# A change to a kernel

A Trainium2 kernel in Tile. Each change is traced through the code before it is run; then its result is given, and at the end why.

## The inputs

From the reference program:

~~~python
D_MODEL = 1024
BATCH = 1
SEQ = 512
DEPTH = 1
GRID_W = 64
CTX_LEN = 256
N_ADA = 6
DIFF_HEADS = 8
DIFF_DH = 64
Q_W = 2 * DIFF_HEADS * DIFF_DH
K_W = 2 * DIFF_HEADS * DIFF_DH
V_W = DIFF_HEADS * 2 * DIFF_DH
ATTN_OUT = V_W
Q_BLK = 128
ROPE_BASE = 10000.0
SGU_CHUNK = 128
SGU_GROUPS = 8
SGU_W = 1024
SGU_GROUP_W = SGU_W // SGU_GROUPS
Z_W = 2 * SGU_W
GATE_W = 2 * D_MODEL
IN_W = Q_W + K_W + V_W + Z_W + GATE_W
PEER_HEADS = 8
PEER_N_KEYS = 128
PEER_N_EXPERTS = PEER_N_KEYS * PEER_N_KEYS
PEER_TOPK = 16
PEER_PK_DIM = 128
PEER_Q_DIM = 2 * PEER_PK_DIM
PEER_BLK = 128
RMS_EPS = 1e-6
kernel_name = 'hybrid_diffattn_sgu_peer_dit_layer'
_drawn_inputs = setup_inputs
def setup_inputs(seed: int = 0) -> dict:
    key = jax.random.key(seed)
    ks = jax.random.split(key, 28)
    D = D_MODEL
    def nrm(k, shape, scale):
        return jax.random.normal(k, shape, jnp.float32) * scale
    return {
        'x': nrm(ks[0], (BATCH, SEQ, D), 1.0),
        'c': nrm(ks[1], (BATCH, D), 1.0),
        'ctx': nrm(ks[2], (BATCH, CTX_LEN, D), 1.0),
        'c_ctx': nrm(ks[3], (D,), 1.0),
        'w_ada': nrm(ks[4], (DEPTH, D, N_ADA * D), 0.2 * D ** -0.5),
        'b_ada': nrm(ks[5], (DEPTH, N_ADA * D), 0.02),
        'g_pre_mix': 1.0 + nrm(ks[6], (DEPTH, D), 0.02),
        'g_post_mix': 1.0 + nrm(ks[7], (DEPTH, D), 0.02),
        'g_pre_ffn': 1.0 + nrm(ks[8], (DEPTH, D), 0.02),
        'g_post_ffn': 1.0 + nrm(ks[9], (DEPTH, D), 0.02),
        'w_in': nrm(ks[10], (DEPTH, D, IN_W), D ** -0.5),
        'b_gate': nrm(ks[11], (DEPTH, GATE_W), 0.02),
        'lambda_q1': nrm(ks[12], (DEPTH, DIFF_DH), 0.1),
        'lambda_k1': nrm(ks[13], (DEPTH, DIFF_DH), 0.1),
        'lambda_q2': nrm(ks[14], (DEPTH, DIFF_DH), 0.1),
        'lambda_k2': nrm(ks[15], (DEPTH, DIFF_DH), 0.1),
        'subln_g': 1.0 + nrm(ks[16], (DEPTH, 2 * DIFF_DH), 0.02),
        'sgu_ln_g': 1.0 + nrm(ks[17], (DEPTH, SGU_W), 0.02),
        'sgu_ln_b': nrm(ks[18], (DEPTH, SGU_W), 0.02),
        'sgu_w': nrm(ks[19], (DEPTH, SGU_GROUPS, SGU_CHUNK, SGU_CHUNK), SGU_CHUNK ** -0.5),
        'sgu_b': 1.0 + nrm(ks[20], (DEPTH, SGU_GROUPS, SGU_CHUNK), 0.02),
        'w_branch_attn': nrm(ks[21], (DEPTH, ATTN_OUT, D), ATTN_OUT ** -0.5),
        'w_branch_sgu': nrm(ks[22], (DEPTH, SGU_W, D), SGU_W ** -0.5),
        'w_out': nrm(ks[23], (DEPTH, D, D), D ** -0.5),
        'peer_w_query': nrm(ks[24], (DEPTH, D, PEER_HEADS * PEER_Q_DIM), D ** -0.5),
        'peer_sub_keys': nrm(ks[25], (DEPTH, 2, PEER_N_KEYS, PEER_PK_DIM), PEER_PK_DIM ** -0.5),
        'peer_u': nrm(ks[26], (DEPTH, PEER_N_EXPERTS, D), D ** -0.5),
        'peer_v': nrm(ks[27], (DEPTH, PEER_N_EXPERTS, D), D ** -0.5),
    }
def setup_inputs(seed=0):
    import zlib
    import numpy as np
    out = dict(_drawn_inputs(seed))
    spreads = {}
    factors = {'g_pre_mix': 6.108,
     'g_post_mix': 7.556,
     'g_pre_ffn': 2.878,
     'g_post_ffn': 8.0,
     'b_gate': 8.0,
     'lambda_q1': 4.827,
     'lambda_k1': 2.951,
     'lambda_q2': 8.0,
     'lambda_k2': 4.675,
     'subln_g': 8.0,
     'sgu_ln_g': 8.0,
     'sgu_ln_b': 8.0,
     'sgu_b': 8.0}
    for name, (base, spread) in spreads.items():
        noise = np.random.default_rng([zlib.crc32(name.encode()), seed]).standard_normal(out[name].shape)
        drawn = base * np.exp(spread * noise) if base else spread * noise
        out[name] = __import__('jax').numpy.asarray(drawn.astype(out[name].dtype))
    for name, factor in factors.items():
        out[name] = (out[name] * factor).astype(out[name].dtype)
    return out
~~~

## The kernel

This version passes the check below. Parts that the changes do not touch are left out, as marked.

~~~python
import math
from collections import deque
from contextlib import ExitStack
import numpy as np
import concourse.bacc as bacc
import concourse.bass as bass
import concourse.tile as tile
from concourse import mybir
from concourse.bass_utils import run_bass_kernel_spmd
from concourse.masks import make_identity
F32 = mybir.dt.float32
F32R = mybir.dt.float32r
BF16 = mybir.dt.bfloat16
I32 = mybir.dt.int32
U32 = mybir.dt.uint32
AF = mybir.ActivationFunctionType
ALU = mybir.AluOpType
AX = mybir.AxisListType
PSUM = bass.MemoryType.PSUM
DRAM = bass.MemoryType.DRAM
P = 128
D = 1024
T = 512
NX = 256
NC_ = 8
NT = 4
GRID_W = 64
TOPK = 16
NH = 8
EPS = 1e-6
LAM_INIT = 0.8 - 0.6 * math.exp(0.0)
NEG = -3.0e38
C_GPM, C_GPOM, C_GPF, C_GPOF, C_ADA, C_GATE, C_SUB = 0, 8, 16, 24, 32, 80, 96
N_COLS = 97
R_C, R_CC, R_LNG, R_LNB, R_SB, R_LAM = 0, 1024, 2048, 3072, 4096, 5120
N_ROWS = 5376
IDX_V, IDX_K, IDX_Q, IDX_ZU, IDX_ZV = 0, 8, 16, 24, 32
IDX_GS, IDX_BS, IDX_GA, IDX_BA, IDX_OUT, IDX_QRY = 40, 48, 56, 64, 72, 80
N_W = 96
NA = 1
NB = NT - NA
TB = NB * P
AHEAD = 3
GCH = 8
NBLK = 128
SPILL = 74
def body(ctx, nc, tc, a, out):
    cp = ctx.enter_context(tc.tile_pool(name="cp", bufs=1))
    sm = ctx.enter_context(tc.tile_pool(name="sm", bufs=4))
    dp = ctx.enter_context(tc.tile_pool(name="dp", bufs=1, space=DRAM))
    wp = ctx.enter_context(tc.tile_pool(name="wp", bufs=3))
    fs = ctx.enter_context(ExitStack())
    fp = fs.enter_context(tc.tile_pool(name="fp", bufs=1))
    hs = ExitStack()
    hp_ = hs.enter_context(tc.tile_pool(name="hp", bufs=1))
    ident = cp.tile([P, P], F32, name="ident")
    make_identity(nc, ident)
    ones = cp.tile([P, P], F32, name="ones")
    nc.vector.memset(ones, 1.0)
    mhalf = cp.tile([P, 1], F32, name="mhalf")
    nc.vector.memset(mhalf, -0.5)
    cols = cp.tile([P, N_COLS], F32, name="cols")
    nc.sync.dma_start(cols, a["cols"])
    xnew_d = dp.tile([NT, P, D], F32, name="xnew_d")
    gS_d = dp.tile([SPILL, P, TB], F32, name="gS_d")
    G_d = dp.tile([NBLK // GCH, P, TB, GCH], F32, name="G_d")
    def rsqrt(o, x, scale, eps):
        n = o.shape[-1]
        nc.vector.tensor_scalar(o, x, scale, eps, op0=ALU.mult, op1=ALU.add)
        nc.gpsimd.tensor_tensor(o, o, mhalf.to_broadcast([P, n]), op=ALU.pow)
    def bcast_row(dst, off, n):
        nc.sync.dma_start(dst, a["rows"][:, off:off + n].to_broadcast([P, n]))
    U_START, U_QRY = (2, 0), ((1, 3), (1, 3))
    n_ahead = SPILL + AHEAD
    EARLY = 4
    plains = [IDX_ZU + g for g in range(EARLY, 8)] + [IDX_GS + n for n in range(5)] + [IDX_GA + n for n in range(4, 8)]
    def plan():
        for i in range(8):
            yield "w", IDX_V + i
        for g in range(EARLY):
            yield "w", IDX_ZU + g
        for i in range(8):
            yield "w2", IDX_V + i
        more = iter(plains)
        for j in range(NH):
            yield "w", IDX_Q + j
            yield "w", IDX_K + j
            if j:
                yield "w", next(more)
        for n in more:
            yield "w", n
        for i in range(8):
            yield "w", IDX_ZV + i
            yield "a", 16 + 2 * i
            yield "a", 17 + 2 * i
        for n in range(5, 8):
            yield "w", IDX_GS + n
        for n in range(4):
            yield "w", IDX_GA + n
        for n in range(8):
            yield "w", IDX_BS + n
            yield "a", 32 + n
        for n in range(8):
            yield "w", IDX_BA + n
            yield "a", 40 + n
        for i in range(8):
            yield "w", IDX_OUT + i
        us = iter(range(n_ahead))
        for k, kind in enumerate(("q", "w")):
            for _ in range(U_START[k]):
                yield "u", next(us)
            for i in range(16):
                yield kind, IDX_QRY + i
                if i % 4 in U_QRY[k]:
                    yield "u", next(us)
        for b in us:
            yield "u", b
        for b in range(NBLK):
            if b >= SPILL and b + AHEAD < NBLK:
                yield "u", b + AHEAD
            yield "v", b
    order = list(plan())
    place = {k: i for i, k in enumerate(order)}
    assert len(place) == len(order)
    on_pool = ({("w", IDX_K + i) for i in range(16)}
               | {("w", IDX_QRY + i) for i in range(16)} | {("q", IDX_QRY + i) for i in range(0, 16, 2)})
    dest, ready, raws = {}, {}, {}
    lows, hold = deque(), [False]
    RAWS, SPLITS = 4, 3
    state = {"load": 0, "split": 0}
    def w_load(i):
        kind, n = order[i]
        src = {"w": lambda: a["w"][n], "w2": lambda: a["w"][n], "q": lambda: a["w"][n], "a": lambda: a["wada"][n], "u": lambda: a["uT"][n],
               "v": lambda: a["uv"][n * P:(n + 1) * P, D:]}[kind]()
        r = wp.tile([P, D], F32, name="w_raw", tag="w_raw", bufs=RAWS)
        nc.sync.dma_start(r, src)
        raws[i] = r
    def w_split(i):
# ... lines 139 to 144 left out
        else:
            hi = wp.tile([P, D], F32R, name="w_hi", tag="w_hi", bufs=3)
            lo = wp.tile([P, D], F32R, name="w_lo", tag="w_lo", bufs=3)
# ... lines 148 to 152 left out
    def w_low(upto=None):
        while lows and (upto is None or lows[0][0] <= upto):
            i, lo, r, hi = lows.popleft()
            eng = nc.gpsimd if order[i] in on_pool else nc.vector
            eng.tensor_tensor(lo, r, hi.bitcast(F32), op=ALU.subtract)
    def w_ahead(loads, splits):
        while state["load"] < min(loads, len(order)):
            w_load(state["load"])
            state["load"] += 1
        while state["split"] < min(splits, len(order)):
            w_split(state["split"])
            state["split"] += 1
    def w_get(kind, n, splits=SPLITS):
        i = place[kind, n]
        w_ahead(i + RAWS, i + splits)
        w_low(i)
        return ready.pop(i)
    def mm3(ps, lh, ll, rh, rl, first, last):
        nc.tensor.matmul(ps, lh, rh, start=first, stop=False)
        nc.tensor.matmul(ps, lh, rl, start=False, stop=False)
        nc.tensor.matmul(ps, ll, rh, start=False, stop=last)
    hT = [hp_.tile([P, NC_, T], F32R, name=f"hT{k}") for k in range(2)]
    vnat = fp.tile([P, 6, D], F32, name="vnat", tag="big_a")
    zu_d = dp.tile([8, P, T], F32, name="zu_d")
    gs_d = dp.tile([5, P, T], F32, name="gs_d")
    ga_d = dp.tile([8, P, T], F32, name="ga_d")
    rc_d = dp.tile([1, NX], F32, name="rc_d")
    rows_d = dp.tile([4, D], F32, name="rows_d")
    mod = cp.tile([P, 2, 48], F32, name="mod")
    sil = [fp.tile([P, D], F32, name="sil0")]
    att = ExitStack()
    ap_ = att.enter_context(tc.tile_pool(name="attn1", bufs=1))
    hcT = [ap_.tile([P, NC_, NX], F32R, name=f"hcT{k}") for k in range(2)]
    ET = mybir.EngineType
    by_hand = {ET.Pool, ET.DVE, ET.Activation, ET.PE}
    with tc.manual_schedule(engines=by_hand), tc.tile_pool(name="st0", bufs=1) as s0, tc.tile_pool(name="st0w", bufs=4) as s0w:
        xT = s0.tile([P, NC_, T], F32, name="xT")
        cT = s0.tile([P, NC_, NX], F32, name="cT")
        for c in range(0, NC_, 2):
            nc.sync.dma_start(xT[:, c:c + 2], a["xT"][:, c:c + 2])
        sil.append(s0.tile([P, D], F32, name="sil1"))
        bcast_row(sil[0], R_C, D)
        sca = s0.tile([P, 2, 8], F32, name="sca")
        rb = [s0.tile([P, n], F32, name=f"rb{n}") for n in (T, NX)]
        ws, cn = {}, []
        def ada_load(c, k):
            for i in (8 + c, c):
                ws[k, i] = s0w.tile([P, D], F32, name="ada_w", bufs=8)
                nc.sync.dma_start(ws[k, i], a["wada"][i])
# ... lines 202 to 207 left out
        def dots(c, k, parts=(0, 1)):
            for i in [(8 + c, c)[p] for p in parts]:
                junk = s0w.tile([P, D], BF16, name="ada_j", bufs=1)
                nc.vector.scalar_tensor_tensor(junk, ws.pop((k, i)), 1.0, sil[k], op0=ALU.mult, op1=ALU.mult,
                                               accum_out=mod[:, k, i:i + 1])
            if parts == (0,):
                return
            both = mod[:, k, c:16:8]
            nc.vector.tensor_tensor(both, both, cols[:, C_ADA + c:C_ADA + 16:8], op=ALU.add)
            nc.vector.scalar_tensor_tensor(sca[:, k, c:c + 1], mod[:, k, 8 + c:9 + c], 1.0, cols[:, C_GPM + c:C_GPM + c + 1],
                                           op0=ALU.add, op1=ALU.mult)
        def modulate(c, k):
            src, dst = ((xT, hT), (cT, hcT))[k]
            nc.vector.scalar_tensor_tensor(src[:, c], src[:, c], sca[:, k, c:c + 1], rb[k], op0=ALU.mult, op1=ALU.mult)
            nc.scalar.activation(dst[0][:, c], src[:, c], AF.Identity, bias=mod[:, k, c:c + 1])
        def modulate_low(c, k):
            src, dst = ((xT, hT), (cT, hcT))[k]
            nc.vector.scalar_tensor_tensor(dst[1][:, c], src[:, c], mod[:, k, c:c + 1], dst[0][:, c].bitcast(F32),
                                           op0=ALU.add, op1=ALU.subtract)
        with tc.tile_pool(name="ps0", bufs=1, space=PSUM) as ps0:
            ssq = rb[0]
            for c in range(NC_):
# ... lines 230 to 232 left out
                sq = s0w.tile([P, T], F32, name="sq", bufs=3)
                nc.scalar.activation(sq, xT[:, c], AF.Square)
                nc.vector.tensor_tensor(ssq, ssq, sq, op=ALU.add)
            pss = ps0.tile([P, NT], F32, name="pss")
# ... lines 237 to 239 left out
            rx = s0.tile([P, NT], F32, name="rx")
# ... lines 241 to 244 left out
            pr = ps0.tile([P, T], F32, name="prb")
# ... lines 246 to 255 left out
        for i in range(2):
            cn.append(vnat[:, NT + i])
            nc.sync.dma_start(cn[i], a["ctx"][i])
        def ctx_norm():
            rc = s0.tile([P, 2], F32, name="rc")
            for i in range(2):
                nc.scalar.activation(cn[i], cn[i], AF.Square, accum_out=rc[:, i:i + 1])
            rsqrt(rc, rc, 1.0 / D, EPS)
            nc.sync.dma_start(rc_d.rearrange("o (i p) -> p (o i)", p=P), rc)
        with tc.tile_pool(name="psv", bufs=1, space=PSUM) as psv:
            def v_part(kind, src, tiles, row0, ahead):
                pv = [psv.tile([P, 512], F32, name=f"pv{i}") for i in range(2 * tiles)]
                for c in range(NC_):
                    wh, wl = w_get(kind, IDX_V + c)
                    ahead(c)
                    for half in range(2):
                        r = slice(half * 512, half * 512 + 512)
                        for i in range(tiles):
# ... lines 274 to 276 left out
                            if c == NC_ - 1:
                                d = vnat[:, row0 + i, r]
                                if i % 2:
                                    nc.scalar.activation(d, p, AF.Copy)
                                else:
                                    nc.vector.tensor_copy(d, p)
            def ahead_x(c):
# ... lines 284 to 289 left out
                if c + 1 < NC_:
                    modulate(c + 1, 0)
                    w_low()
                    modulate_low(c + 1, 0)
                else:
                    w_low()
                if c + 2 < NC_:
# ... lines 297 to 304 left out
            def chain_ctx(c):
                if c + 2 < NC_:
                    ada_load(c + 2, 1)
                if c + 1 < NC_:
                    dots(c + 1, 1)
                modulate(c, 1)
                modulate_low(c, 1)
            def early(g):
                wh, wl = w_get("w", IDX_ZU + g)
                w_low()
                ps = psv.tile([P, 512], F32, name=f"pv{4 + g % 4}")
                for c in range(NC_):
                    w = slice(c * P, c * P + P)
                    mm3(ps, wh[:, w], wl[:, w], hT[0][:, c], hT[1][:, c], c == 0, c == NC_ - 1)
                chain_ctx(g)
                o = s0w.tile([P, T], F32, name="sq", bufs=3)
                nc.scalar.activation(o, ps, AF.Copy)
                nc.sync.dma_start(zu_d[g], o)
            def ahead_ctx(c):
                w_low()
                if c + EARLY < NC_:
                    chain_ctx(c + EARLY)
# ... lines 327 to 332 left out
    onat = fp.tile([P, NT, D], F32, name="onat", tag="big_b")
    with att, tc.tile_pool(name="at1", bufs=1) as a1, tc.tile_pool(name="at2", bufs=2) as a2, \
            tc.tile_pool(name="pss", bufs=1, space=PSUM) as pss, \
            tc.tile_pool(name="psp", bufs=2, space=PSUM) as psp, tc.tile_pool(name="psb", bufs=1, space=PSUM) as psb:
        lamr = a1.tile([P, 256], F32, name="lamr")
        bcast_row(lamr, R_LAM, 256)
        ld = a1.tile([P, 64], F32, name="ld")
        le = a1.tile([P, 2], F32, name="le")
# ... lines 341 to 344 left out
        nlam = a1.tile([P, 1], F32, name="nlam")
        nc.vector.tensor_tensor(nlam, le[:, 1:2], le[:, 0:1], op=ALU.subtract)
        nc.vector.tensor_scalar_add(nlam, nlam, -LAM_INIT)
        ropeC = a1.tile([P, T], F32, name="ropeC")
        nc.sync.dma_start(ropeC, a["rope"][0])
        ropeS = a1.tile([P, T], F32, name="ropeS")
        nc.sync.dma_start(ropeS, a["rope"][1])
        ENG_QR = nc.gpsimd
        ENG_KR = nc.vector
        ENG_QL = nc.gpsimd
        ENG_KL = nc.vector
# ... lines 356 to 358 left out
        def hi_lo(hi, lo, src, eng=nc.vector):
            nc.scalar.activation(hi, src, AF.Copy)
            eng.tensor_tensor(lo, src, hi.bitcast(F32), op=ALU.subtract)
        def proj(j):
            ks[j] = a2.tile([P, 2, 2, T + NX], F32R, name="ks")
            for part in (2, 0, 1):
                if part != 1:
                    wh, wl = w_get("w", (IDX_K, None, IDX_Q)[part] + j)
                src, n = (hcT, NX) if part == 1 else (hT, T)
                ps = psp.tile([P, 512], F32, name="ps_proj")
                for c in range(NC_):
# ... lines 370 to 377 left out
                raw = a2.tile([P, T], F32, name="rp_raw")
                nc.scalar.activation(raw, ps, AF.Copy)
                sw = a2.tile([P, T], F32, name="rp_sw", bufs=1)
                nc.vector.stream_shuffle(sw, raw, [(k + 16) % 32 for k in range(32)])
                (ENG_QR if part else ENG_KR).tensor_tensor(raw, raw, ropeC, op=ALU.mult)
                nc.vector.tensor_tensor(sw, sw, ropeS, op=ALU.mult)
                nc.vector.tensor_tensor(raw, raw, sw, op=ALU.add)
                raws_[j, part] = raw
                yield n / T
        def parts(j, part, ps):
# ... lines 388 to 398 left out
            qs[j] = a2.tile([P, 2, T], F32R, name="qs")
            ql = a2.tile([P, T], F32R, name="ql", bufs=1)
# ... lines 401 to 404 left out
        def plain(w, dst):
            wh, wl = w_get("w", w)
            ps = psp.tile([P, 512], F32, name="ps_proj")
            for c in range(NC_):
                w = slice(c * P, c * P + P)
                mm3(ps, wh[:, w], wl[:, w], hT[0][:, c], hT[1][:, c], c == 0, c == NC_ - 1)
            o = a2.tile([P, T], F32, name="plain")
            nc.scalar.activation(o, ps, AF.Copy)
            nc.sync.dma_start(dst, o)
        places = [zu_d[g] for g in range(EARLY, 8)] + [gs_d[n] for n in range(5)] + [ga_d[n] for n in range(4, 8)]
        more = iter(zip(plains, places))
        def scores(j, t):
            ps = pss.tile([P, 2, T + NX], F32, name="ps_s")
# ... lines 418 to 423 left out
            mx = sm.tile([P, 2], F32, name="mx")
            nc.vector.reduce_max(mx, ps, axis=AX.X)
            nc.vector.tensor_scalar_mul(mx, mx, -0.125)
            E = a2.tile([P, 2, T + NX], F32, name="E")
            z = sm.tile([P, 2], F32, name="z", bufs=10)
# ... lines 429 to 431 left out
            rz = sm.tile([P, 2], F32, name="rz", bufs=10)
            nc.vector.reciprocal(rz, z)
            w = sm.tile([P, 1], F32, name="wz")
# ... lines 435 to 438 left out
        def av_t(j, t, E, rz):
            pt = psb.tile([P, 6, P], F32, name="ps_t", bufs=1)
            for k in range(6):
                nc.tensor.transpose(pt[:, k], E[:, 0, k * P:k * P + P], ident)
            aT = a2.tile([P, 6, P], F32, name="aT")
            nc.scalar.activation(aT[:, 0:3], pt[:, 0:3], AF.Copy)
            nc.vector.tensor_copy(aT[:, 3:6], pt[:, 3:6])
            return j, t, aT, rz
        def av(j, t, aT, rz):
            if t == 0:
                st["o"] = psb.tile([P, NT, P], F32, name="ps_o", bufs=1)
                st["ss"] = sm.tile([P, NT], F32, name="o_ss", bufs=2)
                st["rz"] = sm.tile([P, NT], F32, name="o_rz", bufs=2)
# ... lines 452 to 455 left out
            junk = a2.tile([P, P], F32, name="o_j")
            nc.scalar.activation(junk, po[:, t], AF.Square, scale=rz[:, 0:1], accum_out=st["ss"][:, t:t + 1])
            if t == NT - 1:
                r = sm.tile([P, NT], F32, name="o_r", bufs=2)
# ... lines 460 to 468 left out
        AV_AT = 1.4
        PER = 6.6
        prev = None
        for j in range(NH):
            units = proj(j + 1) if j + 1 < NH else iter(())
            for t in range(NT):
                cur = (j, t) + scores(j, t)
# ... lines 476 to 497 left out
    mg = [fp.tile([P, NC_, T], F32R, name="mg0", tag="big_a"), None]
    with tc.tile_pool(name="sg1", bufs=1) as s1, tc.tile_pool(name="sg2", bufs=2) as s2:
        vln = s1.tile([P, NT, D], F32, name="vln", tag="x16")
        lng = s1.tile([P, D], F32, name="lng")
        lnb = s1.tile([P, D], F32, name="lnb")
        sgb = s1.tile([P, 8, P], F32, name="sgb")
        wsT = s1.tile([P, 8, P], F32, name="wsT")
        big = [s1.tile([P, NC_, T], F32R, name=f"sT{k}", tag=f"big{k}") for k in range(2)]
        with tc.tile_pool(name="pz", bufs=1, space=PSUM) as pzp, tc.tile_pool(name="pu", bufs=2, space=PSUM) as pu:
            us = {}
            def z_u(g):
                us[g] = s2.tile([P, T], F32, name="u_g", bufs=3)
                nc.sync.dma_start(us[g], zu_d[g])
                nc.scalar.activation(us[g], us[g], AF.Gelu)
            LN_POOL = 0
            ZU = 2
            zs = s1.tile([P, NT, 2], F32, name="zs")
            def ada_late(i):
                w = w_get("a", i)
                junk = s2.tile([P, D], BF16, name="ad_j", bufs=1)
                nc.vector.scalar_tensor_tensor(junk, w, 1.0, sil[0], op0=ALU.mult, op1=ALU.mult,
                                               accum_out=mod[:, 0, i:i + 1])
            for half in range(2):
                pz = [pzp.tile([P, 512], F32, name=f"pz{t}") for t in range(NT)]
                for c2 in range(4):
                    wh, wl = w_get("w", IDX_ZV + half * 4 + c2)
                    if half == 0 and c2 == 2:
                        bcast_row(lng, R_LNG, D)
# ... lines 526 to 542 left out
            for t in range(NT):
                v = vln[:, t]
                s = sm.tile([P, 1], F32, name="ln_s")
                nc.vector.tensor_tensor(s, zs[:, t, 0:1], zs[:, t, 1:2], op=ALU.add)
                nc.vector.tensor_scalar_mul(s, s, -1.0 / D)
                junk = s2.tile([P, D], BF16, name="ln_j", bufs=1)
                ss = sm.tile([P, 1], F32, name="ln_ss")
                nc.scalar.activation(junk, v, AF.Square, bias=s, accum_out=ss)
                rsqrt(ss, ss, 1.0 / D, 1e-5)
                nc.vector.tensor_scalar(v, v, s, ss, op0=ALU.add, op1=ALU.mult)
                (nc.gpsimd if t < LN_POOL else nc.vector).tensor_tensor(v, v, lng, op=ALU.mult)
                nc.vector.tensor_tensor(v, v, lnb, op=ALU.add)
            gates = {}
            def product(w, src, name):
                wh, wl = w_get("w", w)
                pg = pu.tile([P, T], F32, name=name)
                for c in range(NC_):
                    w = slice(c * P, c * P + P)
                    mm3(pg, wh[:, w], wl[:, w], src[0][:, c], src[1][:, c], c == 0, c == NC_ - 1)
                return pg
            def gate_logits(k, n, away=None):
                pg = product((IDX_GS, IDX_GA)[k] + n, hT, "ps_g")
                g = gates[k, n] = s2.tile([P, T], F32, name="gate", bufs=5)
                nc.scalar.activation(g, pg, AF.Copy)
                if away is not None:
                    nc.sync.dma_start(away, gates.pop((k, n)))
            def gate(k, n, away):
                if (k, n) not in gates:
                    gates[k, n] = s2.tile([P, T], F32, name="gate", bufs=5)
                    nc.sync.dma_start(gates[k, n], away[n])
                b = C_GATE + 8 * (1 - k) + n
                nc.scalar.activation(gates[k, n], gates[k, n], AF.Sigmoid, bias=cols[:, b:b + 1])
                return gates.pop((k, n))
            def mix(g):
                u = us.pop(g)
                pm = pu.tile([P, NT, P], F32, name="ps_m")
                for t in range(NT):
                    nc.tensor.matmul(pm[:, t], vln[:, t, g * P:g * P + P], wsT[:, g], start=True, stop=True)
                m = s2.tile([P, NT, P], F32, name="m_g", bufs=1)
                nc.vector.tensor_tensor(m, pm, sgb[:, g:g + 1].to_broadcast([P, NT, P]), op=ALU.add)
                mf = m.rearrange("p a b -> p (a b)")
                nc.vector.tensor_tensor(mf, mf, u, op=ALU.mult)
                nc.scalar.activation(big[0][:, g], mf, AF.Copy)
                nc.vector.tensor_tensor(big[1][:, g], mf, big[0][:, g].bitcast(F32), op=ALU.subtract)
# ... lines 587 to 594 left out
            msgu = s1.tile([P, NC_, T], F32, name="msgu", tag="x16")
# ... lines 596 to 600 left out
            oT = [s1.tile([P, NC_, T], F32R, name=f"oT{k}", tag=f"big{k}") for k in range(2)]
            subg = s1.tile([P, 1], F32, name="subg")
            nc.vector.tensor_scalar_mul(subg, cols[:, C_SUB:C_SUB + 1], 1.0 - LAM_INIT)
            for j in range(NH):
                po = pu.tile([P, T], F32, name="ps_ot", tag="ps_m")
# ... lines 606 to 610 left out
            mg[1] = fp.tile([P, NC_, T], F32R, name="mg1", tag="big_b")
# ... lines 612 to 625 left out
            pm = pu.tile([32, P], F32, name="pm_rows", tag="ps_m")
            nc.tensor.transpose(pm, m[:, 16:48], ident)
            mrow = s2.tile([32, P], F32, name="mrow", bufs=1)
# ... lines 629 to 631 left out
    late = ctx.enter_context(tc.tile_pool(name="late", bufs=1, side="right"))
    h2B = [late.tile([P, NC_, TB], F32R, name=f"h2B{k}") for k in range(2)]
    h2A = [late.tile([P, D], F32, name=f"h2A{t}") for t in range(NA)]
    eidx = late.tile([P, NA, P], I32, name="eidx")
    gate = late.tile([P, NT, P], F32, name="gate")
    psu = ctx.enter_context(tc.tile_pool(name="psu", bufs=2, space=PSUM))
    ctx.enter_context(tc.manual_schedule(engines=by_hand))
    with tc.tile_pool(name="o1", bufs=1) as o1, tc.tile_pool(name="o2", bufs=2) as o2:
        rowt = {}
        for i, k in enumerate(("gg1", "sh2", "gsc2")):
            t = o1.tile([P, D], F32, name=f"row_{k}")
            nc.sync.dma_start(t, rows_d[i:i + 1].to_broadcast([P, D]))
            rowt[k] = t
        RING = 2
        for c in range(RING, NC_):
            dest["w", IDX_OUT + c] = [o1.tile([P, D], F32R, name=f"wo{c}{k}") for k in range(2)]
        with tc.tile_pool(name="py", bufs=1, space=PSUM) as pyp:
            y, xt, yn, ss = {}, {}, {}, {}
            wo = []
            def product_y(c, tiles):
                wh, wl = wo[c]
                for t in tiles:
                    q = slice(t * P, t * P + P)
                    for half in range(2):
                        r = slice(half * 512, half * 512 + 512)
                        mm3(y[t][:, r], mg[0][:, c, q], mg[1][:, c, q], wh[:, r], wl[:, r], c == 0, c == NC_ - 1)
            def norm_y(t):
                xt[t] = o2.tile([P, D], F32, name="x_nat")
                nc.sync.dma_start(xt[t], a["x"][t])
                yn[t] = o2.tile([P, D], F32, name="yn", bufs=NB) if t < NB else h2A[t - NB]
                r1 = sm.tile([P, 1], F32, name="r1")
                nc.scalar.activation(yn[t], y[t], AF.Square, accum_out=r1)
                rsqrt(r1, r1, 1.0 / D, EPS)
                nc.vector.scalar_tensor_tensor(yn[t], y.pop(t), r1, rowt["gg1"], op0=ALU.mult, op1=ALU.mult)
            def x_new(t):
                nc.vector.tensor_tensor(xt[t], xt[t], yn[t], op=ALU.add)
                nc.sync.dma_start(xnew_d[t], xt[t])
                ss[t] = sm.tile([P, 1], F32, name="ss2")
                nc.scalar.activation(yn[t], xt[t], AF.Square, accum_out=ss[t])
                rsqrt(ss[t], ss[t], 1.0 / D, EPS)
            def norm_h2(t):
                nc.vector.scalar_tensor_tensor(yn[t], xt[t], ss[t], rowt["gsc2"], op0=ALU.mult, op1=ALU.mult)
                nc.vector.tensor_tensor(yn[t], yn[t], rowt["sh2"], op=ALU.add)
            def turn_h2(t):
                pt = pyp.tile([P, NC_, P], F32, name="ps_h2t", tag=f"py{1 + t % 2}")
                for c in range(NC_):
                    nc.tensor.transpose(pt[:, c], yn[t][:, c * P:c * P + P], ident)
                q = slice(t * P, t * P + P)
                nc.scalar.activation(h2B[0][:, :, q], pt, AF.Copy)
                nc.vector.tensor_tensor(h2B[1][:, :, q], pt, h2B[0][:, :, q].bitcast(F32), op=ALU.subtract)
            for t in range(2):
                y[t] = pyp.tile([P, D], F32, name=f"py{t}")
            for c in range(NC_):
                wo.append(w_get("w", IDX_OUT + c, 2 if c == NC_ - 1 else SPLITS))
                product_y(c, range(2))
            for t in range(2):
                norm_y(t)
                x_new(t)
            for t in range(2, NT):
                y[t] = pyp.tile([P, D], F32, name="py2" if t == 2 else "py3", tag=f"py{2 if t == 2 else 0}")
                for c in range(NC_):
                    product_y(c, [t])
                if t == 2:
                    norm_h2(0)
                    norm_h2(1)
                    norm_y(2)
                    x_new(2)
                    norm_h2(2)
            w_ahead(place["u", 1] + RAWS, place["u", 1] + 2)
            for t in range(NB):
                turn_h2(t)
            norm_y(NT - 1)
            x_new(NT - 1)
            norm_h2(NT - 1)
    fs.close()
    ring = ctx.enter_context(tc.tile_pool(name="ring", bufs=AHEAD + 2))
    ge = ctx.enter_context(tc.tile_pool(name="ge", bufs=1))
    acc = [ge.tile([P, D], F32, name=f"acc{t}") for t in range(NA)]
    def u_pass(b, w=None):
        wh, wl = w or w_get("u", b)
        ps = psu.tile([P, TB], F32, name="ps_u")
        for c in range(NC_):
            w = slice(c * P, c * P + P)
            mm3(ps, wh[:, w], wl[:, w], h2B[0][:, c], h2B[1][:, c], c == 0, c == NC_ - 1)
        g = ring.tile([P, TB], F32, name="gS")
        nc.scalar.activation(g, ps, AF.Gelu)
        if b < SPILL:
            nc.sync.dma_start(gS_d[b], g)
            return None
        return g
    def gelu_back(b):
        if gS[b] is None:
            gS[b] = ring.tile([P, TB], F32, name="gS")
            nc.sync.dma_start(gS[b], gS_d[b])
    LEAD = 3
    ADV_Q = (2.2, 4.4)
    PICKS_G, PICKS_V = 0.16, 0.26
    RESERVE = 2
    UA = 1
    UB = 1
    G_TO = 42
    G_FROM = 10
    steps = [(t, k) for t in range(NB, NT) for k in range(P)]
    n_steps = len(steps)
    coming, dots_, pend = [], [], []
    def fetch(t, k):
        g = ge.tile([P, 2 * D], F32, name="uv", bufs=LEAD + 2)
        nc.gpsimd.indirect_dma_start(out=g, out_offset=None, in_=a["uv"],
                                     in_offset=bass.IndirectOffsetOnAxis(ap=eidx[:, t - NB, k:k + 1], axis=0))
        return t, k, g
    def dot(t, k, g):
        act = sm.tile([P, 1], F32, name="act")
        junk = ge.tile([P, D], BF16, name="dj")
        nc.vector.scalar_tensor_tensor(junk, g[:, :D], 1.0, h2A[t - NB], op0=ALU.mult, op1=ALU.mult, accum_out=act)
        return t, k, g, act
    def gelus():
        while dots_:
            t, k, g, act = dots_.pop(0)
            nc.scalar.activation(act, act, AF.Gelu)
            nc.scalar.activation(act, act, AF.Copy, scale=gate[:, t, k:k + 1])
            pend.append((t, k, g, act))
    def accumulate(t, k, g, act):
        if k == 0:
            nc.vector.tensor_scalar_mul(acc[t - NB], g[:, D:], act)
        else:
            nc.vector.scalar_tensor_tensor(acc[t - NB], g[:, D:], act, acc[t - NB], op0=ALU.mult, op1=ALU.add)
    def gather_end():
        gelus()
        while pend:
            accumulate(*pend.pop(0))
    def gather_step():
        if len(dots_) + len(pend) > 1:
            gather_end()
        if len(coming) == LEAD or (coming and not steps):
            dots_.append(dot(*coming.pop(0)))
        if steps:
            coming.append(fetch(*steps.pop(0)))
    def gather_to(share):
        while steps and n_steps - len(steps) < n_steps * share:
            gather_step()
    gS = {}
    with tc.tile_pool(name="k1", bufs=1, side="right") as k1:
        iota_i = k1.tile([P, P], I32, name="iota_i")
        nc.gpsimd.iota(iota_i, pattern=[[1, P]], base=0, channel_multiplier=0)
        iota = k1.tile([P, P], F32, name="iota")
        nc.vector.tensor_copy(iota, iota_i)
        iota16 = k1.tile([P, TOPK // 2, 2], BF16, name="iota16")
        nc.vector.tensor_copy(iota16, iota[:, :TOPK].rearrange("p (a b) -> p a b", b=2))
        keysT = k1.tile([P, 2, P], F32, name="keysT")
        nc.sync.dma_start(keysT, a["keysT"])
        val = [k1.tile([P, 16, TOPK], F32, name=f"val{t}") for t in range(NT)]
        idx = [k1.tile([P, 16, TOPK], U32, name=f"idx{t}") for t in range(NT)]
        rq = [k1.tile([P, 16], F32, name=f"rq{t}") for t in range(NT)]
        S = {}
        def top16(v, ix, src, n):
            rp = k1.tile([P, P], F32, name="rp", bufs=2)
            nc.vector.max(v[:, 0:8], src)
            nc.vector.match_replace(rp[:, :n], v[:, 0:8], src, NEG)
            nc.vector.max(v[:, 8:16], rp[:, :n])
            nc.vector.max_index(ix[:, 0:8], v[:, 0:8], src)
            nc.vector.max_index(ix[:, 8:16], v[:, 8:16], rp[:, :n])
        def sides(n, t):
            s = S.pop((n, t))
            for i in range(4):
                top16(val[t][:, n * 4 + i], idx[t][:, n * 4 + i], s[:, i], P)
                yield 1.1
        def merge(t, pool, ef):
            v = val[t].rearrange("p (h s) k -> p h s k", s=2)
            nc.vector.tensor_tensor(val[t], val[t], rq[t].unsqueeze(2).to_broadcast([P, 16, TOPK]), op=ALU.mult)
            cand = k1.tile([P, NH, 112], F32, name="cand")
# ... lines 802 to 807 left out
            best = k1.tile([P, NH, TOPK], F32, name="best")
            pos = k1.tile([P, NH, TOPK], U32, name="pos")
# ... lines 810 to 814 left out
            ij = k1.tile([P, 2, NH, TOPK], F32, name="ij")
            t0 = k1.tile([P, NH, TOPK], U32, name="t0")
            t1 = k1.tile([P, NH, TOPK], F32, name="t1")
# ... lines 818 to 827 left out
            idxb = k1.tile([P, 16, TOPK], BF16, name="idxb")
            nc.vector.tensor_copy(idxb, idx[t])
            ij2 = k1.tile([P, 2, NH * TOPK, 2], BF16, name="ij2")
# ... lines 831 to 833 left out
            for p in range(2):
                eq = pool.tile([P, NH, TOPK, TOPK], BF16, name="eq", bufs=1)
# ... lines 836 to 838 left out
                                        iota16.unsqueeze(1).to_broadcast(shape), op=ALU.is_equal)
                iv = idxb.rearrange("p (h s) k -> p h s k", s=2)[:, :, p]
                nc.vector.tensor_tensor(eq, eq, iv.unsqueeze(2).to_broadcast([P, NH, TOPK, TOPK]), op=ALU.mult)
                w = TOPK // 2
                while w > 1:
                    nc.vector.tensor_tensor(eq[:, :, :, :w], eq[:, :, :, :w], eq[:, :, :, w:2 * w], op=ALU.add)
                    w //= 2
                nc.vector.tensor_tensor(ef[:, p], eq[:, :, :, 0], eq[:, :, :, 1], op=ALU.add)
                yield 3.6
                if p == 0:
                    z = sm.tile([P, NH], F32, name="gz")
                    nc.vector.reduce_sum(z, g, axis=AX.X)
                    nc.vector.reciprocal(z, z)
                    nc.vector.tensor_tensor(g, g, z.unsqueeze(2).to_broadcast([P, NH, TOPK]), op=ALU.mult)
                    yield 0.6
            if t >= NB:
                e = k1.tile([P, NH, TOPK], F32, name="e")
                nc.vector.scalar_tensor_tensor(e, ef[:, 0], 128.0, ef[:, 1], op0=ALU.mult, op1=ALU.add)
                nc.vector.tensor_copy(eidx[:, t - NB].rearrange("p (h k) -> p h k", h=NH), e)
            yield 0.3
        nu = [0]
        def next_u(w=None):
            if nu[0] < n_ahead:
                gS[nu[0]] = u_pass(nu[0], w)
                nu[0] += 1
        efs, done = {}, set()
        todo = deque(), deque()
        def rest(t):
            efs[t] = k1.tile([P, 2, NH, TOPK], F32, name="ef", bufs=2)
            yield from merge(t, k1, efs[t])
            done.add(t)
        def advance(us):
            while us > 0 and any(todo):
                q = todo[0] or todo[1]
                d = next(q[0], None)
                if d is None:
                    q.popleft()
                else:
                    us -= d
            return any(todo)
        with tc.tile_pool(name="pq", bufs=1, space=PSUM) as pq, \
                tc.tile_pool(name="kq", bufs=2, side="right") as k2:
            for _ in range(U_START[0]):
                next_u()
            hA = [[k2.tile([P, NC_, P], F32R, name=f"hA{t}{k}", bufs=1) for k in range(2)] for t in range(NA)]
            for t in range(NA):
                for half in range(2):
                    pT = pq.tile([P, 4, P], F32, name="ps_hA", tag=("ps_qT", "ps_sc")[half])
# ... lines 887 to 892 left out
            def h2T(k, c, t):
                return h2B[k][:, c, t * P:t * P + P] if t < NB else hA[t - NB][k][:, c]
            def scores_of(n, qn, tiles):
                ready_q = None
                for t in tiles + [None]:
                    if ready_q is not None:
                        u, qT = ready_q
                        psc = pq.tile([P, 4, P], F32, name="ps_sc")
                        for i in range(4):
                            nc.tensor.matmul(psc[:, i], qT[:, i], keysT[:, i % 2], start=True, stop=True)
                        S[n, u] = k1.tile([P, 4, P], F32, name="S", bufs=6)
# ... lines 904 to 907 left out
                    if t is not None:
                        pT = pq.tile([P, 4, P], F32, name="ps_qT")
                        for i in range(4):
                            nc.tensor.transpose(pT[:, i], qn[t][:, i], ident)
                        qT = k2.tile([P, 4, P], F32, name="qT")
                        nc.scalar.activation(qT, pT, AF.Copy)
                        ready_q = t, qT
                        for i in range(4):
                            junk = k2.tile([P, P], F32, name=f"qj{i % 2}", bufs=1)
# ... lines 917 to 921 left out
                    yield
            behind = iter(())
            for k, (kind, tiles) in enumerate((("q", [NB, 0]), ("w", [1, 2]))):
                for n in range(4):
                    ps = {t: pq.tile([P, 512], F32, name=f"ps_q{i}{n % 2}") for i, t in enumerate(tiles)}
                    for c2 in range(4):
                        wh, wl = w_get(kind, IDX_QRY + n * 4 + c2)
                        for cc in range(2):
                            c = c2 * 2 + cc
# ... lines 931 to 938 left out
                    for t in tiles:
                        qn[t] = k2.tile([P, 4, P], F32, name="qn", bufs=4)
                        nc.scalar.activation(qn[t], ps[t].rearrange("p (a b) -> p a b", b=P), AF.Copy)
                    behind = scores_of(n, qn, tiles)
            for i, _ in enumerate(behind):
                if i < 2:
                    next_u()
        with tc.tile_pool(name="pg", bufs=3, space=PSUM) as pgp, tc.tile_pool(name="k2", bufs=2, side="right") as k2:
            stg = {}
            PAIR = [P, 8, P // 2, 2]
            iota2 = k2.tile([P, P // 2, 2], BF16, name="iota2", bufs=1)
            nc.vector.tensor_copy(iota2, iota.rearrange("p (a b) -> p a b", b=2))
            pks, oas, obs, eqs = {}, {}, {}, {}
            def picks_of(t):
                while t not in pks:
                    while t not in done:
                        advance(1.0)
                    ef = efs.pop(t)
                    pt = pgp.tile([P, 3, P], F32, name="ps_pk", bufs=1)
                    for k in range(2):
                        nc.tensor.transpose(pt[:, k], ef[:, k].rearrange("p h k -> p (h k)"), ident)
                    nc.tensor.transpose(pt[:, 2], gate[:, t], ident)
                    pk = k2.tile([P, 4, P, 2], BF16, name="pk")
                    nc.scalar.activation(pk[:, 0:3], pt.unsqueeze(3).to_broadcast([P, 3, P, 2]), AF.Copy)
                    g3 = k2.tile([P, P], F32, name="g_rest")
                    nc.vector.tensor_tensor(g3, pt[:, 2], pk[:, 2, :, 0], op=ALU.subtract)
                    nc.vector.tensor_copy(pk[:, 3], g3.unsqueeze(2).to_broadcast([P, P, 2]))
                    nc.vector.tensor_tensor(g3, g3, pk[:, 3, :, 0], op=ALU.subtract)
                    pks[t] = pk, g3
                return pks[t]
            def per_token(pk, k, o):
                return pk[:, k, o * 8:o * 8 + 8].unsqueeze(2).to_broadcast(PAIR)
            def pairs(x):
                return x.rearrange("p t (a b) -> p t a b", b=2)
            def one_hots_a(t, o):
                oa = oas[t, o] = k2.tile([P, 8, P], BF16, name="oh_a")
                nc.vector.tensor_tensor(pairs(oa), iota2.unsqueeze(1).to_broadcast(PAIR), per_token(picks_of(t)[0], 1, o),
                                        op=ALU.is_equal)
            def one_hots_e(t, o):
                eqs[t, o] = eq = k2.tile([P, 8, P], BF16, name="oh_e")
                nc.vector.tensor_tensor(pairs(eq), iota2.unsqueeze(1).to_broadcast(PAIR), per_token(picks_of(t)[0], 0, o),
                                        op=ALU.is_equal)
            def one_hots_b(t, o):
                pk, eq = picks_of(t)[0], eqs.pop((t, o))
                ob = k2.tile([P, 3, 8, P], BF16, name="oh_b")
                obs[t, o] = ob, eq
                for k in range(2):
                    nc.vector.tensor_tensor(pairs(ob[:, k]), pairs(eq), per_token(pk, 2 + k, o), op=ALU.mult)
            def last_part(t, o):
                ob, eq = obs[t, o]
                for i in range(8):
                    nc.scalar.activation(ob[:, 2, i], eq[:, i], AF.Copy, scale=picks_of(t)[1][:, o * 8 + i:o * 8 + i + 1])
            def gate_matrix(t, o):
                oa, (ob, _) = oas.pop((t, o)), obs.pop((t, o))
                if o % 2 == 0:
                    stg[0] = k2.tile([P, NBLK // GCH, 16, GCH], F32, name="stg")
                for q in range(2):
                    pG = pgp.tile([P, 4, P], F32, name="ps_G")
                    for i in range(4):
                        for k in range(3):
                            nc.tensor.matmul(pG[:, i], oa[:, q * 4 + i], ob[:, k, q * 4 + i], start=k == 0, stop=k == 2)
                    tt = o % 2 * 8 + q * 4
                    nc.scalar.activation(stg[0][:, :, tt:tt + 4].rearrange("p c t g -> p t c g"),
                                         pG.rearrange("p t (c g) -> p t c g", g=GCH), AF.Copy)
                if o % 2:
                    tt = t * P + o // 2 * 16
                    nc.sync.dma_start(G_d[:, :, tt:tt + 16].rearrange("c p t g -> p c (t g)"),
                                      stg[0].rearrange("p c t g -> p c (t g)"))
            batches = [(t, o) for t in range(NB) for o in range(16)]
            while 0 not in done:
                advance(4.0)
                next_u()
            for _ in range(UA):
                next_u()
            one_hots_a(*batches[0])
            one_hots_e(*batches[0])
            one_hots_b(*batches[0])
            last_part(*batches[0])
            one_hots_e(*batches[1])
            hold[0] = True
            for _ in range(UB):
                next_u()
            for i, (t, o) in enumerate(batches):
                if i + 1 < len(batches):
                    one_hots_b(*batches[i + 1])
                    one_hots_a(*batches[i + 1])
                gate_matrix(t, o)
                w = w_get("u", nu[0]) if nu[0] < n_ahead - RESERVE else None
                if i + 1 < len(batches):
                    last_part(*batches[i + 1])
                gelus()
                if w is not None:
                    next_u(w)
                advance(2.2)
                gather_end()
                if i >= G_FROM:
                    gather_to(PICKS_G * (i + 1 - G_FROM) / (G_TO - G_FROM) if i < G_TO else 0)
                w_low()
                if i + 2 < len(batches):
                    one_hots_e(*batches[i + 2])
            advance(1000.0)
            while nu[0] < n_ahead:
                next_u()
    with tc.tile_pool(name="e1", bufs=2, side="right") as e1, \
            tc.tile_pool(name="po", bufs=1, space=PSUM) as pop:
        gg2 = e1.tile([P, D], F32, name="gg2", bufs=1)
        def finish(t, src, xn):
            ss = sm.tile([P, 2], F32, name="ss3")
            junk = e1.tile([P, D], BF16, name="dj2", bufs=1)
            halves = [slice(h * 512, h * 512 + 512) for h in range(2)]
            for h in range(2):
                nc.scalar.activation(junk[:, halves[h]], src[:, halves[h]], AF.Square, accum_out=ss[:, h:h + 1])
            r = sm.tile([P, 1], F32, name="r3")
            nc.vector.tensor_tensor(r, ss[:, 0:1], ss[:, 1:2], op=ALU.add)
            rsqrt(r, r, 1.0 / D, EPS)
            o = e1.tile([P, D], F32, name="fin")
            for h in halves:
                nc.vector.scalar_tensor_tensor(o[:, h], src[:, h], r, gg2[:, h], op0=ALU.mult, op1=ALU.mult)
                (nc.gpsimd if h is halves[0] else nc.vector).tensor_tensor(o[:, h], o[:, h], xn[:, h], op=ALU.add)
                nc.sync.dma_start(out[t][:, h], o[:, h])
        def x_back(t):
            xn = e1.tile([P, D], F32, name="xne", bufs=NT)
            nc.sync.dma_start(xn, xnew_d[t])
            return xn
        po = [pop.tile([P, D], F32, name=f"po{t}") for t in range(NB)]
        Gc = {}
        def g_load(c):
            if c < NBLK // GCH:
                Gc[c] = e1.tile([P, TB, GCH], F32, name="Gc")
                nc.sync.dma_start(Gc[c], G_d[c])
        def a_hi(b):
            at = e1.tile([P, TB], F32, name="at")
            nc.vector.tensor_tensor(at, gS.pop(b), Gc[b // GCH][:, :, b % GCH], op=ALU.mult)
            ah = e1.tile([P, TB], F32R, name="ah", bufs=3)
            nc.scalar.activation(ah, at, AF.Copy)
            return at, ah
        def a_lo(at, ah):
            al = e1.tile([P, TB], F32R, name="al", bufs=3)
            nc.vector.tensor_tensor(al, at, ah.bitcast(F32), op=ALU.subtract)
            return ah, al
        def v_pass(b, wh, wl, ah, al, ts, halves=range(2)):
            for t in ts:
                q = slice(t * P, t * P + P)
                for half in halves:
                    r = slice(half * 512, half * 512 + 512)
                    mm3(po[t][:, r], ah[:, q], al[:, q], wh[:, r], wl[:, r], b == 0, b == NBLK - 1)
        TAIL, tail = 2, []
        w_low()
        hold[0] = True
        for b in range(NBLK):
            if b == 0:
                gelu_back(0)
                gelu_back(1)
                g_load(0)
                parts = a_lo(*a_hi(0))
            if b + 2 < NBLK:
                gelu_back(b + 2)
            u_w = None
            if b >= SPILL and b + AHEAD < NBLK:
                u_w = w_get("u", b + AHEAD)
            else:
                v_w = w_get("v", b)
            ah, al = parts
            gelus()
            nxt = None
            if b + 1 < NBLK:
                if (b + 1) % GCH == 0:
                    g_load((b + 1) // GCH)
                nxt = a_hi(b + 1)
            w_low()
            if nxt is not None:
                parts = a_lo(*nxt)
            if u_w is not None:
                gS[b + AHEAD] = u_pass(b + AHEAD, u_w)
                v_w = w_get("v", b)
            if b == NBLK // 2:
                nc.sync.dma_start(gg2, rows_d[3:4].to_broadcast([P, D]))
            if b < NBLK - TAIL:
                v_pass(b, *v_w, ah, al, range(NB))
            else:
                tail.append((b, *v_w, ah, al))
            gather_end()
            if b < SPILL:
                gather_to(PICKS_G + PICKS_V * (b - 3) / (SPILL - 4))
            else:
                gather_to(PICKS_G + PICKS_V + (1 - PICKS_G - PICKS_V) * (b + 1 - SPILL) / (NBLK - SPILL - 7))
            if not steps and coming:
                gather_step()
# ... lines 1127 to 1139 left out
def rope_tables():
# ... lines 1141 to 1145 left out
    for p in range(P):
        pos = rows if (p % 64) < 32 else cols
        ang = (pos * inv[p % 16]).astype(f)
        tab[0, p] = np.cos(ang)
        s = np.sin(ang)
        tab[1, p] = -s if (p % 32) < 16 else s
    return tab
def kernel(x, c, ctx, c_ctx, w_ada, b_ada, g_pre_mix, g_post_mix, g_pre_ffn, g_post_ffn,
# ... lines 1154 to 1156 left out
    A = np.asarray
    x, ctx = A(x)[0], A(ctx)[0]
    w_in, w_out = A(w_in)[0], A(w_out)[0]
    def col(v):
        return A(v).reshape(-1, P).T
    def coltiles(w):
        n = w.shape[1] // P
        return w.reshape(8, P, n, P).transpose(2, 1, 0, 3).reshape(n, P, D)
    def rowhalves(w):
        n = w.shape[1] // 512
        return w.reshape(4, 2, P, n, 512).transpose(3, 0, 2, 1, 4).reshape(4 * n, P, D)
# ... lines 1168 to 1173 left out
    ins = {
        "x": x.reshape(NT, P, D),
        "ctx": ctx.reshape(2, P, D),
        "xT": x.T.reshape(NC_, P, T).transpose(1, 0, 2),
        "ctxT": ctx.T.reshape(NC_, P, NX).transpose(1, 0, 2),
        "cols": np.concatenate([col(g_pre_mix[0]), col(g_post_mix[0]), col(g_pre_ffn[0]), col(g_post_ffn[0]),
                                col(b_ada[0]), col(b_gate[0]), col(subln_g[0])], axis=1),
# ... lines 1181 to 1192 left out
    for name, arr in ins.items():
        arr = np.ascontiguousarray(arr)
        arrays["in_" + name] = arr
        aps[name] = nc.dram_tensor("in_" + name, arr.shape, mybir.dt.from_np(arr.dtype), kind="ExternalInput").ap()
    o = nc.dram_tensor("out_0", (NT, P, D), F32, kind="ExternalOutput").ap()
# ... lines 1198 to 1202 left out
~~~

## The check

Each version is built for the chip and then run in the instruction-level simulator with its race detector on. The run must end, and the outputs must be finite and agree with the reference within bounds. A version can fail by a data race, a semaphore race, a deadlock, NaN or inf, wrong values, a read of memory that it has not written, or a refusal by the build. The simulator fills memory that was never written with NaN and refuses most reads of bytes that still belong to an earlier tile. Tile gives a tile its slot at its first write; tiles of one tag take their slots in the order in which the code first writes them, while other ready work may be reordered; a deadlock over slots is found when the kernel is built.

## Change 1, to the kernel above

~~~diff
--- before.py
+++ after.py
@@ -72,6 +72,8 @@
         nc.sync.dma_start(dst, a["rows"][:, off:off + n].to_broadcast([P, n]))
     U_START, U_QRY = (2, 0), ((1, 3), (1, 3))
     n_ahead = SPILL + AHEAD
+    KEPT = 2
+    u_order = list(range(KEPT, n_ahead)) + list(range(KEPT))
     EARLY = 4
     plains = [IDX_ZU + g for g in range(EARLY, 8)] + [IDX_GS + n for n in range(5)] + [IDX_GA + n for n in range(4, 8)]
     def plan():
@@ -105,7 +107,7 @@
             yield "a", 40 + n
         for i in range(8):
             yield "w", IDX_OUT + i
-        us = iter(range(n_ahead))
+        us = iter(u_order)
         for k, kind in enumerate(("q", "w")):
             for _ in range(U_START[k]):
                 yield "u", next(us)
@@ -715,7 +717,7 @@
             mm3(ps, wh[:, w], wl[:, w], h2B[0][:, c], h2B[1][:, c], c == 0, c == NC_ - 1)
         g = ring.tile([P, TB], F32, name="gS")
         nc.scalar.activation(g, ps, AF.Gelu)
-        if b < SPILL:
+        if KEPT <= b < SPILL:
             nc.sync.dma_start(gS_d[b], g)
             return None
         return g
@@ -859,7 +861,7 @@
         nu = [0]
         def next_u(w=None):
             if nu[0] < n_ahead:
-                gS[nu[0]] = u_pass(nu[0], w)
+                gS[u_order[nu[0]]] = u_pass(u_order[nu[0]], w)
                 nu[0] += 1
         efs, done = {}, set()
         todo = deque(), deque()
@@ -1023,7 +1025,7 @@
                     one_hots_b(*batches[i + 1])
                     one_hots_a(*batches[i + 1])
                 gate_matrix(t, o)
-                w = w_get("u", nu[0]) if nu[0] < n_ahead - RESERVE else None
+                w = w_get("u", u_order[nu[0]]) if nu[0] < n_ahead - RESERVE else None
                 if i + 1 < len(batches):
                     last_part(*batches[i + 1])
                 gelus()
@@ -1087,8 +1089,6 @@
         hold[0] = True
         for b in range(NBLK):
             if b == 0:
-                gelu_back(0)
-                gelu_back(1)
                 g_load(0)
                 parts = a_lo(*a_hi(0))
             if b + 2 < NBLK:
~~~

### Trace

1. Hunks in order.
 - `KEPT = 2` and `u_order` = 2..76, 0, 1: host lists only.
 - `plan()`: `us = iter(u_order)` changes the weight stream `order`, and with it `place["u", n]`. This touches the w_raw (4), w_hi (3) and w_lo (3) rings.
 - `u_pass`: blocks 0 and 1 no longer go to `gS_d`; their `gS` tile stays in `ring` (5 slots).
 - `next_u`: the block index goes through `u_order`.
 - The prefetching `w_get("u", u_order[nu[0]])`: same mapping.
 - Final loop: `gelu_back(0)` and `gelu_back(1)` are removed.

2. Does the ring of `gS` still fit? The last first writes before the final loop are 74, 75, 76, 0, 1: five tiles in `AHEAD + 2` = 5 slots. The next write is `gelu_back(2)`, emitted after `a_hi(0)` has popped and read block 0. At b=1, `gelu_back(3)` follows `a_hi(1)`. The previous order was 74, 75, 76, then 0 and 1 loaded back: the same five. Blocks 2..73 give their slots up after their store. Occupancy closes.

3. Does each `gS` entry exist when read? `gS[0]` and `gS[1]` are filled with g by `next_u`, because `if KEPT <= b < SPILL` is false for them. `gelu_back(b)` for b = 2..73 finds None and loads `gS_d[b]`, stored earlier. For 74..76 it finds a tile and does nothing. `gS_d[0]` and `gS_d[1]` are now neither written nor read. Closed.

4. Do consumers follow the stream? `next_u` asks 2, 3, 4, ... in the sequence that `us` yields. `while nu[0] < n_ahead` ends with 0 and 1. The prefetch and `next_u(w)` use the same `nu[0]`. In this respect the streams agree.

5. Which other lines use a fixed u number? One unmodified line in the o1 section: `w_ahead(place["u", 1] + RAWS, place["u", 1] + 2)`. Let p0 = `place["w", IDX_OUT + 7]`. Before the change u 1 was the second u, so place = p0+2: loads through p0+5, splits through p0+3. Now u 1 is the last of the 77. After p0 come 2 u, 16 q with 8 u, 16 w with 8 u, then the other 59 u: 109 entries. So `place["u", 1]` = p0+109, and the call asks for splits through p0+110, which is ("v", 0).

6. What has been split by then? `w_get("w", IDX_OUT + c, 2 ...)` at c=7 reached index p0+1, that is u 2. OUT+2..7 have `dest` tiles, so the w_hi ring holds OUT+0, OUT+1 and u 2. Every `product_y` matmul is emitted before the `w_ahead` line, so OUT+0 and OUT+1 can be released. Their two slots serve p0+2 (u 3) and p0+3 (q 80): exactly the old extent. The split of p0+4 (u 4 or the next q, by the `U_QRY` interleave) then needs the slot of u 2. Part of `w_split` is left out; its visible ring branch allocates `w_hi` and `w_lo` with `bufs=3`, and the only printed `dest` entries are OUT weights.

7. When can u 2 be released? Its readers are the matmuls of `u_pass(2)`, first emitted in `next_u()` under `U_START[0]`, after this whole call. They read `h2B[0]`, which `turn_h2` writes by `nc.scalar.activation(h2B[0][:, :, q], pt, AF.Copy)`, emitted after the `w_ahead` line. All of DVE, Activation, PE and Pool are under `tc.manual_schedule(engines=by_hand)`, so this order is kept on those engines.

8. Could the unseen engine of the hi write avoid the cycle? The load side gives the same result. `w_ahead` emits loads through p0+112 into 4 `w_raw` slots. `w_low` also reads r, and for u weights its subtraction runs on DVE and is emitted only when `w_low` is called, after this call unless the omitted lines flush it. Even with a flush, the hi and lo of u 2 stay needed by `u_pass(2)`. For a split on ACT: the p0+4 split waits for the `u_pass(2)` matmuls, which wait for the h2B copy behind that split in ACT's order. If on DVE, `h2B[1]`'s subtraction sits behind it in the same way. On Pool the later `rsqrt` of `norm_y(NT - 1)` would stand behind it, while tiles of one tag are still first written in code order. Over 100 splits are requested against three slots, ahead of the first consumer.

9. Forecast: the ring of `gS` and the kept blocks are sound, but the unmodified `place["u", 1]` now points to the end of the u stream. The prefetch must take about 109 w_hi and w_lo tiles before any u matmul is emitted, and the slots wait on instructions ordered behind them. This is met at build time as a slot deadlock, before any value is computed.

Verdict before the run: it deadlocks (chance of passing: 3 in 100).

### Result

The version deadlocked.

~~~text
DeadlockException: Deadlock detected!
Tile w_hi_5868 (needed by I-5870, InstActivation from kernel.py::150) is waiting for a slot of tag 'w_hi' (without tag= or offset=, a tile's tag is its name) of pool 'wp' (bufs=3); all of that tag's slots are held by w_hi_5466, w_hi_5860, w_hi_5864.
Tile ps_h2t_6318 (needed by I-6319, InstMatmult from kernel.py::680) is waiting for a slot of tag 'py1' of pool 'py' (bufs=1); all of that tag's slots are held by ps_h2t_6296.
Tile w_raw_5650 (needed by I-5651, InstDMACopy from kernel.py::138) is waiting for a slot of tag 'w_raw' (without tag= or offset=, a tile's tag is its name) of pool 'wp' (bufs=4); all of that tag's slots are held by w_raw_5642, w_raw_5644, w_raw_5646, w_raw_5648.
If the tiles on a line above must be live at the same time, raise bufs= for their tag or give some of them another tag.
  line 1198, in kernel: with tile.TileContext(nc) as tc, ExitStack() as es:
~~~

## Trying a fix

Step 5 found it: `place["u", 1]` now marks the stream's end. `w_hi_5868`, needed by I-5870 at line 150, fits step 6's fourth split past `p0`, its three slots held by 5466, 5860 and 5864. `w_raw_5650` similarly finds all four raw slots held.

~~~diff
--- before.py
+++ after.py
@@ -700,5 +700,5 @@
                     x_new(2)
                     norm_h2(2)
-            w_ahead(place["u", 1] + RAWS, place["u", 1] + 2)
+            w_ahead(place["u", u_order[1]] + RAWS, place["u", u_order[1]] + 2)
             for t in range(NB):
                 turn_h2(t)
~~~

`u_order[1]` is 3, at `p0` + 2, so loads end at `p0` + 5 and splits at `p0` + 3, the extent of the passing version. No space is added. What remains is the ring `gS`: 74, 75, 76, 0 and 1 fill its five slots, and `gelu_back(2)` waits only for `a_hi(0)`, emitted earlier. A fault hidden behind the build stop, in the final loop or left-out lines, is the residual risk. Chance of passing: 91 in 100.

The patched version passed the check.

The pass confirms that pointing the read-ahead at `u_order[1]` cures the fault for the check, and that the kept blocks and the `gS` ring work with it. It adds no order and gives up no part of the change. The forecast's "waits only for `a_hi(0)`" holds for the slot: `gelu_back(2)` also reads what `u_pass(2)` stored in `gS_d[2]`. The patched version was not run on a chip.

## Why change 1 failed

The deciding rule comes from the check's description and the printed code: a tile waits for a free slot of its tag, and engines in `by_hand` keep the order in which the code emits their instructions. A read-ahead may therefore ask for a new ring tile only where that tile finds a free slot or a slot whose readers can finish without anything ordered behind the blocked write. Here the readers of u 2 need the copies into `h2B[0]`, which stand behind the blocked activation on the same engine. Before the change the second u entry was ("u", 1), so the same line asked for only two splits beyond u 0, and the slots of OUT+0 and OUT+1 served them.

On a chip. The build stops while the instructions are being ordered, so no program exists and nothing reaches a chip.

The trace in hindsight. The forecast was right, by the true cause. Step 5 decided it, by asking which unmodified line still used a fixed u number; its counts +2, +109 and +110 hold on recounting, and so does step 9's 109, which is +2 to +110. Steps 6 to 8 rested in part on the left-out body of `w_split`; the message settles the doubt of step 8 by naming an activation as the blocked instruction. That u 2 is among the named holders is likely, not shown. The five-slot count of step 2 was not reached in the first build; the patched version ran with it and passed.

To carry over. When a change reorders a shared stream, search every unmodified use of a position in it, such as `place["u", 1]`, and recount how many ring tiles that use now demands before the first consumer is emitted.
